# A change to a kernel

A Trainium2 kernel in Tile. Each change is traced through the code before it is run; then its result is given, and at the end why.

## The inputs

From the reference program:

~~~python
D_MODEL = 1024
BATCH = 1
SEQ = 1024
DEPTH = 1
DA_HEADS = 4
DA_HEAD_DIM = 64
DA_V_DIM = 2 * DA_HEAD_DIM
DA_QK_WIDTH = DA_HEADS * 2 * DA_HEAD_DIM
DA_WIDTH = DA_HEADS * DA_V_DIM
Q_BLOCK = 128
HB_HEADS = 4
HB_HEAD_DIM = 64
HB_WIDTH = HB_HEADS * HB_HEAD_DIM
MAX_NEG_LOGIT = 80.0
GC_HEADS = 4
GC_KEY_DIM = 32
GC_VAL_DIM = 64
GC_KEY_WIDTH = GC_HEADS * GC_KEY_DIM
GC_WIDTH = GC_HEADS * GC_VAL_DIM
GC_GATE_RANK = 16
GC_GATE_NORMALIZER = 16.0
CHUNK = 64
N_BRANCH = 3
D_FF = 4 * D_MODEL
N_MOD = 6
EPS = 1e-6
IN_SIZES = (DA_QK_WIDTH, DA_QK_WIDTH, DA_WIDTH,
            HB_WIDTH, HB_WIDTH, HB_WIDTH, HB_WIDTH, HB_WIDTH,
            GC_KEY_WIDTH, GC_KEY_WIDTH, GC_WIDTH, GC_WIDTH,
            GC_GATE_RANK, GC_GATE_RANK,
            N_BRANCH * D_MODEL)
D_IN = (2 * DA_QK_WIDTH + DA_WIDTH + 5 * HB_WIDTH + 2 * GC_KEY_WIDTH + 2 * GC_WIDTH
        + 2 * GC_GATE_RANK + N_BRANCH * D_MODEL)
DEPTH_2 = 2
HEAD_DIM = 64
ROPE_THETA = 500000.0
GRID_W = 64
def setup_inputs(seed=0):
    out = dict(first_inputs(seed))
    for name, value in second_inputs(seed + 1).items():
        if name != "x":
            out[name + "_2"] = value
    return out
def setup_inputs(seed=0):
    import zlib
    import numpy as np
    out = dict(_drawn_inputs(seed))
    spreads = {}
    factors = {'diff_subln_g': 4.325,
     'hgrn_norm_g': 4.165,
     'gla_gate_b': 4.848,
     'gla_norm_g': 4.706,
     'norm_mix_2': 2.85,
     'even_gmlp_norm_2': 4.384,
     'even_b_spatial_2': 4.292,
     'odd_cq_norm_2': 8.0,
     'odd_ckv_norm_2': 8.0,
     'odd_dq_norm_2': 8.0,
     'odd_dk_norm_2': 8.0,
     'final_norm_2': 2.837}
    for name, (base, spread) in spreads.items():
        noise = np.random.default_rng([zlib.crc32(name.encode()), seed]).standard_normal(out[name].shape)
        drawn = base * np.exp(spread * noise) if base else spread * noise
        out[name] = __import__('jax').numpy.asarray(drawn.astype(out[name].dtype))
    for name, factor in factors.items():
        out[name] = (out[name] * factor).astype(out[name].dtype)
    return out
~~~

## The kernel

This version passes the check below. Parts that the changes do not touch are left out, as marked.

~~~python
from contextlib import ExitStack, contextmanager
import concourse.bass as bass
import concourse.tile as tile
from concourse import mybir
F32 = mybir.dt.float32
FR = mybir.dt.float32r
BF = mybir.dt.bfloat16
I32 = mybir.dt.int32
U32 = mybir.dt.uint32
AF = mybir.ActivationFunctionType
ALU = mybir.AluOpType
AX = mybir.AxisListType
# ... lines 13 to 15 left out
NT = 8
# ... lines 17 to 19 left out
class Kern:
# ... lines 21 to 25 left out
    def setup(self, ctx):
        nc, tc, a = self.nc, self.tc, self.a
        self.const = ctx.enter_context(tc.tile_pool(name="const", bufs=1))
# ... lines 29 to 33 left out
        self.W = (self.wp, 2, 2)
# ... lines 35 to 49 left out
    def mm(self, name="mm"):
        return self.psmm.tile([128, 2, 512], F32, name=name, tag="mm")
    def mb(self, name="mb"):
        if self.pss:
            return self.pss.tile([128, 512], F32, name=name, tag="s", bufs=3)
        return self.mm(name)[:, 0, :]
    def pair(self):
        if self.pss:
            return [self.mb(), self.mb()]
        p = self.mm()
# ... lines 60 to 71 left out
    def split_into(self, src, hi, lo, leng=None):
        nc = self.nc
        nc.scalar.activation(hi, src, AF.Copy)
        (nc.gpsimd if leng == "pool" else nc.vector).tensor_tensor(
            lo, src, hi.bitcast(F32), op=ALU.subtract)
# ... lines 77 to 79 left out
    def whalf(self, *srcs, W=None):
        pool, nr, nh, hl = (W or self.W) + ((None,) if len(W or self.W) == 3 else ())
# ... lines 82 to 88 left out
        hi = hl.tile([128, 1024], FR, name="whi", tag="whi", bufs=nh)
        lo = hl.tile([128, 1024], FR, name="wlo", tag="wlo", bufs=nh)
        self.split_into(raw[:, :o], hi[:, :o], lo[:, :o], leng=self.lo_engine())
        return hi, lo
# ... lines 93 to 98 left out
    def w128(self, w, c0, W=None):
        return self.parts(self.whalf(self.wsrc(w, 0, 8, c0, 128), W=W), 128)
    def w256(self, w, c0, W=None):
        r = []
        for g in range(2):
            r += self.parts(self.whalf(self.wsrc(w, 512 * g, 4, c0, 256), W=W), 256)
        return r
    def row(self, src, n, name, pool, bufs=None, off=0):
        kw = {} if bufs is None else {"bufs": bufs}
        t = pool.tile([128, n], F32, name=name, tag=name, **kw)
        self.nc.sync.dma_start(t, dap(src, off, [[0, 128], [1, n]]))
        return t
    def colrow(self, cols, out, n):
        nc = self.nc
        for k0 in range(0, n, 4):
            p = self.tp()
            for k in range(k0, min(n, k0 + 4)):
                nc.tensor.transpose(p[:, k - k0, :], cols[:, k:k + 1].to_broadcast([128, 128]), self.ident)
            m = min(n, k0 + 4) - k0
            nc.scalar.activation(out[:, k0 * 128:(k0 + m) * 128].rearrange("p (k j) -> p k j", k=m),
                                 p[:, :m, :], AF.Copy)
# ... lines 120 to 165 left out
    def cols_T(self, xs, hT, t0, g, sh, pool, by_class=False):
# ... lines 167 to 169 left out
        for k0 in range(0, 8, 4 // n):
# ... lines 171 to 175 left out
            for k in ks:
                pv = p[:, (k - k0) * n:(k - k0 + 1) * n, :].rearrange("p a b -> p (a b)")
                hi, lo = [x[:, k, t0 * 128:t0 * 128 + w] for x in hT]
                if by_class:
                    pv = pv.rearrange("p (t j c) -> p t c j", t=n, c=4)
                    hi, lo = [x.rearrange("p (t c j) -> p t c j", t=n, c=4) for x in (hi, lo)]
                if sh is None and by_class:
# ... lines 183 to 185 left out
                    self.split_into(f, *[x.rearrange("p t c j -> p (t c j)") for x in (hi, lo)], leng="pool")
                elif sh is None:
                    nc.scalar.activation(hi, pv, AF.Copy, scale=g[:, k:k + 1])
                    nc.vector.scalar_tensor_tensor(lo, pv, g[:, k:k + 1], hi.bitcast(F32),
                                                   op0=ALU.mult, op1=ALU.subtract)
                else:
                    f = pool.tile([128, 512], F32, name="ctf", tag="ctf", bufs=2)[:, :w]
                    nc.vector.tensor_scalar(f, pv, g[:, k:k + 1], sh[:, k:k + 1], op0=ALU.mult, op1=ALU.add)
                    self.split_into(f, hi, lo, leng=self.lo_engine())
# ... lines 195 to 205 left out
    def proj_T(self, wl, hT, out, h, k0=0):
        for k, w in enumerate(wl):
            self.mm3(out, w, [x[:, k0 + k, h * 512:(h + 1) * 512] for x in hT], k == 0, k == len(wl) - 1)
    def proj_T2(self, wl, hT, k0=0):
        p = self.mm()
# ... lines 211 to 213 left out
    def proj_N(self, wl, hT, t, out, k0=0):
        for k, w in enumerate(wl):
# ... lines 216 to 222 left out
    def condition(self, pool):
# ... lines 224 to 228 left out
        self.cond = self.const.tile([128, 8], F32, name="cond")
        nc.scalar.activation(self.cond, p[:, 0, 0:8], AF.Silu)
# ... lines 231 to 254 left out
    def ada_sums(self, s, pool, tag, bufs, acc=None):
        nc, a = self.nc, self.a
        begun = acc is not None
        if not begun:
            acc = pool.tile([128, 1024], F32, name="aacc", tag="aacc")
        for k in range(8):
            w = pool.tile([128, 1024], F32, name="wad", tag=tag, bufs=bufs)
            nc.sync.dma_start(w, a["ada_w"][k * 128:(k + 1) * 128, s * 1024:(s + 1) * 1024])
            if k or begun:
                nc.vector.scalar_tensor_tensor(acc, w, self.cond[:, k:k + 1], acc, op0=ALU.mult, op1=ALU.add)
            else:
                nc.vector.tensor_scalar(acc, w, self.cond[:, k:k + 1], None, op0=ALU.mult)
        return acc
    def ada(self, s, pool, tag, bufs, ps):
        nc = self.nc
        acc = self.ada_sums(s, pool, tag, bufs)
        p = ps("pada")
        for j in range(8):
            nc.tensor.matmul(p[:, j:j + 1], acc[:, j * 128:(j + 1) * 128], self.one, start=True, stop=True)
# ... lines 274 to 279 left out
    def q_stack(self, src, pb, dst, scale=1.0):
        nc = self.nc
        ob = 64 - pb
        nc.scalar.activation(dst[pb:pb + 64], src, AF.Copy, scale=scale)
        nc.vector.scalar_tensor_tensor(dst[ob:ob + 64], src, scale, dst[pb:pb + 64].bitcast(F32),
                                       op0=ALU.mult, op1=ALU.subtract)
    def k_stack(self, src, pb, kh, kl, both=True):
        nc = self.nc
        ob = 64 - pb
        nc.scalar.activation(kh[pb:pb + 64], src, AF.Copy)
# ... lines 290 to 304 left out
    def p_transpose(self, e, pt, qi, sp=None):
        nc = self.nc
        for kg in range(2):
# ... lines 308 to 310 left out
            hi, lo = [x[:, :, qi * 128:(qi + 1) * 128] for x in pt[kg]]
            if kg and sp is not None:
                f = sp.tile([128, 4, 128], F32, name="pf", tag="pf", bufs=2)
                nc.scalar.activation(f, p, AF.Copy)
                nc.gpsimd.tensor_scalar(hi, f, 1.0, 0.0, op0=ALU.mult, op1=ALU.add)
                nc.gpsimd.tensor_tensor(lo, f, hi.bitcast(F32), op=ALU.subtract)
            else:
                self.split_into(p, hi, lo)
    def branch_a(self, hT, oa, first):
        nc, tc, a = self.nc, self.tc, self.a
        W = a["w_in"]
        with ExitStack() as ctx:
# ... lines 323 to 330 left out
            nc.vector.tensor_reduce(out=ls[:, 0:2], in_=l2, axis=AX.X, op=ALU.add)
# ... lines 332 to 337 left out
            ones = sp.tile([128, 128], F32, name="ones")
            nc.vector.memset(ones, 1.0)
# ... lines 340 to 343 left out
            for hp in range(2):
                vt = [sp.tile([128, NT, 256], FR, name="dv%d" % i, tag="dv%d" % i) for i in range(2)]
                self.proj_N2(self.w256(W, 1024 + hp * 256) if hp else first, hT, lambda t2, p: self.split_into(
                    p, *[x[:, 2 * t2:2 * t2 + 2, :] for x in vt]), self.mb)
                for h in (2 * hp, 2 * hp + 1):
# ... lines 349 to 351 left out
                    p = self.proj_T2(self.w128(W, h * 128), hT)
                    for i in range(2):
                        self.q_stack(p[64 * i:64 * i + 64], 64 * i, Q[i], -0.125)
                    p = self.proj_T2(self.w128(W, 512 + h * 128), hT)
# ... lines 356 to 358 left out
                    self.diff_head(sp, Q, KK, [x[:, :, (h % 2) * 128:(h % 2) * 128 + 128] for x in vt],
                                   tab, nlam, ones, gcol, oa, h)
    def diff_head(self, sp, Q, KK, V, tab, nlam, ones, gcol, oa, h):
        nc = self.nc
        for qr in range(4):
            pt = self.pt_tiles(sp, 2)
            rc = sp.tile([128, 2], F32, name="drc", tag="drc", bufs=2)
            for qi in range(2):
# ... lines 367 to 369 left out
                for i in range(2):
                    p = self.mm("ps")
# ... lines 372 to 378 left out
                    E.append(e)
# ... lines 380 to 388 left out
            for qi in range(2):
                nc.tensor.transpose(po[:, 256 + 128 * qi:384 + 128 * qi], rc[:, qi:qi + 1].to_broadcast([128, 128]),
# ... lines 391 to 393 left out
            nc.scalar.activation(sq, po[:, 256:512], AF.Copy)
            nc.vector.tensor_tensor(o, po[:, :256], sq, op=ALU.mult)
            nc.scalar.activation(sq, o, AF.Square)
            nc.tensor.matmul(po[:, :256], ones, sq, start=True, stop=True)
# ... lines 398 to 421 left out
    def softplus_neg_abs(self, z, sp, bias=None):
# ... lines 423 to 431 left out
    def cumsums(self, la, lb):
        nc = self.nc
        one = self.one.to_broadcast([128, 128])
# ... lines 435 to 439 left out
    def scan_group(self, sp, q, kf, kb, cf, cb, V, nh, escale, out):
# ... lines 441 to 444 left out
        def products(xk, xq, done):
            for h in range(nh):
                p = self.mm("pA").rearrange("p a (c j) -> p (a c) j", j=128)
# ... lines 448 to 453 left out
        products(xk, q, lambda h, p: nc.scalar.activation(A[h], p, AF.Copy))
        L = 64
        while L >= 1:
# ... lines 457 to 459 left out
            rf = f[:, :, 0, L - 1:L].to_broadcast([128, n, L])
            rb = b[:, :, 1, 0:1].to_broadcast([128, n, L])
# ... lines 462 to 475 left out
            m = self.lmask[L][:, None, :].to_broadcast([128, 8, 128])
# ... lines 477 to 480 left out
        for d, (k, cum, e) in enumerate(((kf, cf, 127), (kb, cb, 0))):
            kd = sp.tile([128, 1024], F32, name="xk", tag="xk", bufs=2)
            last = ch(cum)[:, :, e:e + 1]
            nc.vector.tensor_tensor(ch(kd), last.to_broadcast([128, 8, 128]), ch(cum), op=ALU.subtract)
# ... lines 485 to 487 left out
            for g in range(2):
# ... lines 489 to 491 left out
                nc.scalar.activation(kn[:, 4 * g:4 * g + 4, :], p, AF.Copy)
# ... lines 493 to 499 left out
            for i, c in enumerate(order[:-1]):
                if i % per == 0:
                    p = self.mm("pS").rearrange("p a (c j) -> p (a c) j", j=nv)
# ... lines 503 to 511 left out
            S.append(s)
            QD.append(qd)
        for j in range(nh // 2):
            p = self.mm("pO").rearrange("p a (c j) -> p (a c) j", j=128)
# ... lines 516 to 527 left out
    def head_norm_gate(self, sp, p, gcol, gate, dst, row):
# ... lines 529 to 537 left out
        nc.gpsimd.tensor_tensor(sq, sq, gate, op=ALU.mult)
        nc.sync.dma_start(dst[row:row + 128, :], sq)
    def proj_V(self, w, hT, V):
        self.proj_N2(w, hT, lambda t2, p: self.nc.vector.tensor_copy(V[:, 2 * t2:2 * t2 + 2, :], p), self.mb)
    def branch_b(self, hT, dst):
        nc, tc, a = self.nc, self.tc, self.a
        W = a["w_in"]
        with tc.tile_pool(name="hb", bufs=1) as sp:
# ... lines 546 to 553 left out
            self.proj_V(self.w256(W, 2304), hT, V)
            for i in range(2):
                q = sp.tile([128, 1024], F32, name="hq", tag="hq")
                sg = sp.tile([128, 1024], F32, name="hg", tag="hg")
                p = self.proj_T2(self.w128(W, 1536 + 128 * i), hT)
                nc.scalar.activation(q, p, AF.Silu)
                nc.vector.tensor_scalar(q, q, 0.125, None, op0=ALU.mult)
                p = self.proj_T2(self.w128(W, 2560 + 128 * i), hT)
# ... lines 562 to 564 left out
                for d in range(2):
                    k = sp.tile([128, 1024], F32, name="hk%d" % d, tag="hk%d" % d)
                    l = sp.tile([128, 1024], F32, name="hl%d" % d, tag="hl%d" % d)
                    kk.append(k)
                    la.append(l)
                    z = self.proj_T2(self.w128(W, 1792 + 256 * d + 128 * i), hT)
# ... lines 571 to 583 left out
    def branch_c(self, hT, dst, mid):
        nc, tc, a = self.nc, self.tc, self.a
        W = a["w_in"]
        with tc.tile_pool(name="gc", bufs=1) as sp:
# ... lines 588 to 593 left out
            p = self.mm("plr")
            wl = self.parts(self.whalf(self.wsrc(W, 0, 8, 3584, 32)), 32, n=8)
# ... lines 596 to 599 left out
            p = self.proj_T2(self.w128(W, 2816), hT)
            nc.scalar.activation(q, p, AF.Copy, scale=32.0 ** -0.5)
            k_ = sp.tile([128, 1024], F32, name="gk")
            p = self.proj_T2(self.w128(W, 2944), hT)
# ... lines 604 to 606 left out
            for d in range(2):
                b = self.col("gla_gate_b", d)
                p = self.mm("pz")
# ... lines 610 to 616 left out
                la.append(l)
            self.cumsums(*la)
            V = sp.tile([128, 8, 256], F32, name="gv")
            self.proj_V(self.w256(W, 3072), hT, V)
            sD = self.dram.tile([256, 1024], F32, name="sD")
            for j in range(2):
                sg = sp.tile([128, 1024], F32, name="gg", tag="gg")
                pg = self.proj_T2(self.w128(W, 3328 + 128 * j), hT)
# ... lines 625 to 654 left out
    def gate_cols(self, hT, gD, j, sp, W):
        nc = self.nc
        wl = self.w128(self.a["w_in"], 3616 + j * 128, W=W)
        s = sp.tile([128, 1024], F32, name="gst", tag="gst", bufs=2)
        for h in range(2):
            p = self.pj()
            self.proj_T(wl, hT, p, h)
            nc.scalar.activation(s[:, h * 512:(h + 1) * 512], p, AF.Copy)
# ... lines 663 to 667 left out
    def merge_ab(self, oT, gD, mD, sp, sf):
        nc = self.nc
        for j in range(8):
            wl = self.parts(self.whalf(self.up("w_up_a", 4, j), self.up("w_up_b", 2, j)), 128, n=6)
            acc = None
            for br, k0, nk in ((0, 0, 4), (1, 4, 2)):
                i = (2 * j + br) % 8
                if i < 4:
                    G = sp.tile([128, 1024], F32, name="gG", tag="gab", bufs=4)
                else:
                    n = "whi" if i < 6 else "wlo"
                    G = sf.tile([128, 1024], FR, name=n, tag=n, bufs=2).bitcast(F32)
# ... lines 680 to 686 left out
                if acc is not None:
                    nc.gpsimd.tensor_tensor(G, G, acc, op=ALU.add)
                acc = G
            nc.sync.dma_start(mD[j * 128:(j + 1) * 128, :], acc)
# ... lines 691 to 703 left out
    def out_proj(self, T, w, xin, xout, gt, sp, fin, n, W):
        nc = self.nc
        X = []
        self.exp_ln_table()
        ws = [self.w256(w, 0, W)]
        for t2 in range(4):
            x = sp.tile([128, 2, 1024], F32, name="xo", tag="xo", bufs=4)
            nc.sync.dma_start(x, dap(xin, 2 * t2 * 128 * 1024, [[1024, 128], [128 * 1024, 2], [1, 1024]]))
            X.append(x)
        for g in range(4):
            cs = slice(g * 256, (g + 1) * 256)
            def evac(t2, p):
                x = X[t2][:, :, cs]
                if gt is None:
                    nc.vector.tensor_tensor(x, p, x, op=ALU.add)
                else:
                    y = sp.tile([128, 2, 256], F32, name="xy", tag="xy", bufs=1)
                    nc.vector.tensor_tensor(y, p, gt[:, None, cs].to_broadcast([128, 2, 256]), op=ALU.mult)
                    nc.gpsimd.tensor_tensor(x, x, y, op=ALU.add)
                if g == 3:
                    nc.sync.dma_start(dap(xout, 2 * t2 * 128 * 1024, [[1024, 128], [128 * 1024, 2], [1, 1024]]), X[t2])
                    if t2 % n == n - 1:
                        fin(2 * (t2 + 1 - n), [X[i][:, u, :] for i in range(t2 + 1 - n, t2 + 1) for u in range(2)])
            self.proj_N2(ws.pop() if g == 0 else self.w256(w, g * 256, None if g % 2 else W), T, evac, self.mb)
    def norm_cols(self, xs, hT, t0, g, sh, sp):
        nc = self.nc
        n = len(xs)
        st = sp.tile([128, 2 * n], F32, name="nst", tag="nst", bufs=4)
        for u in range(n):
            self.ssq(xs[u], st[:, u:u + 1], sp.tile([128, 1024], F32, name="sqs", tag="sqs", bufs=2))
        self.rstd(st[:, 0:n], 1024, st[:, n:2 * n])
        for u in range(n):
            nc.vector.tensor_scalar(xs[u], xs[u], st[:, n + u:n + u + 1], None, op0=ALU.mult)
        self.cols_T(xs, hT, t0, g, sh, sp)
    def mlp(self, hT, Y, sp, W2, gt, xin, last):
        nc, a = self.nc, self.a
        w1, w2 = a["mlp_w1"], a["mlp_w2"]
        def hidden(b):
            r = []
            for i in range(2):
                p = self.proj_T2(self.w128(w1, b * 256 + i * 128), hT)
                s = sp.tile([128, 1024], F32, name="ms", tag="ms", bufs=2)
                t = [sp.tile([128, 1024], FR, name="mr%d" % j, tag="mr%d" % j, bufs=4) for j in range(2)]
                nc.scalar.activation(s, p, AF.Relu)
                nc.gpsimd.tensor_tensor(s, s, s, op=ALU.mult)
                self.split_into(s, *t)
                r.append(t)
            return r
        r = hidden(0)
        for b in range(16):
            nxt = hidden(b + 1) if b < 15 else None
            if b == 15:
                ready = last()
            wl = [self.whalf(self.wsrc(w2, b * 256 + i * 128, 1, 0, 1024), W=W2) for i in range(2)]
            for t in range(NT):
                p = self.mm("py")
                for h in range(2):
                    for i in range(2):
                        self.mm3(p[:, h, :], [x[:, t * 128:(t + 1) * 128] for x in r[i]],
                                 [x[:, h * 512:(h + 1) * 512] for x in wl[i]], i == 0, i == 1)
                pv = p.rearrange("p a b -> p (a b)")
                y = Y[:, t, :]
                if b == 0:
                    nc.scalar.activation(y, pv, AF.Copy)
                elif b < 15:
                    nc.vector.tensor_tensor(y, pv, y, op=ALU.add)
                if b == 14:
                    x = sp.tile([128, 1024], F32, name="ms", tag="ms", bufs=2)
                    nc.sync.dma_start(x, xin[t * 128:(t + 1) * 128, :])
                    nc.vector.tensor_tensor(y, y, gt, op=ALU.mult)
                    nc.gpsimd.tensor_tensor(y, y, x, op=ALU.add)
                elif b == 15:
                    n = "mr%d" % (1 - t // 2 % 2)
                    x = sp.tile([128, 1024], FR, name=n, tag=n, bufs=4).bitcast(F32)
                    nc.vector.tensor_tensor(x, pv, gt, op=ALU.mult)
                    (nc.gpsimd if t >= 2 else nc.vector).tensor_tensor(y, y, x, op=ALU.add)
                    ready(t, x)
            r = nxt
    def norm_mod(self, xin, gname, hT, sp, weights):
        nc, a = self.nc, self.a
        X = [[sp.tile([128, 1024], F32, name=n, tag=n, bufs=4) for n in ("xt", "xn")] for _ in range(NT)]
        G, sh = [sp.tile([128, 1024], F32, name=n) for n in ("mG", "msh")]
        ones = sp.tile([128, 128], F32, name="mones")
        nc.vector.memset(ones, 1.0)
        self.condition(sp)
        acc = [sp.tile([128, 1024], F32, name="macc%d" % i) for i in range(3)]
        for i, src in ((1, dap(a["ada_b"], 1024, [[0, 1], [1, 1024]])), (2, dap(a[gname], 0, [[0, 1], [1, 1024]])),
                       (0, dap(a["ada_b"], 0, [[0, 1], [1, 1024]]))):
            nc.gpsimd.memset(acc[i], 0.0)
            nc.sync.dma_start(acc[i][0:1, :], src)
        def row(x):
            p = self.mm()
            for h in range(2):
                nc.tensor.matmul(p[:, h, :], ones, x[:, h * 512:(h + 1) * 512], start=True, stop=True)
            return p.rearrange("p a b -> p (a b)")
# ... lines 799 to 807 stand in the diff
                w = weights()
            for u in range(2):
                x, xn = X[t0 + u]
                nc.sync.dma_start(x, xin[(t0 + u) * 128:(t0 + u + 1) * 128, :])
                self.ssq(x, st[:, u:u + 1], xn)
            self.rstd(st[:, 0:2], 1024, st[:, 2:4])
            for u in range(2):
                x, xn = X[t0 + u]
                nc.vector.scalar_tensor_tensor(xn, x, st[:, 2 + u:3 + u], G, op0=ALU.mult, op1=ALU.mult)
                (nc.gpsimd if t0 else nc.vector).tensor_tensor(xn, xn, sh, op=ALU.add)
                for k in (0, 4):
                    p = self.tp()
                    for v in range(4):
                        nc.tensor.transpose(p[:, v, :], xn[:, (k + v) * 128:(k + v + 1) * 128], self.ident)
                    self.split_into(p, *[y[:, k:k + 4, (t0 + u) * 128:(t0 + u + 1) * 128] for y in hT])
        self.vectors(sp)
        return w
    def mlp_tail(self, Y, fg, x2, g2, h, sp):
        nc = self.nc
        T = []
        def ready(t, x):
            T.append((t, Y[:, t, :], x))
            n = len(T)
            if n < 2:
                return
            st = sp.tile([128, 4 * n], F32, name="tst", tag="tst", bufs=2)
            for u, (t, y, x) in enumerate(T):
                nc.scalar.activation(x, y, AF.Square, accum_out=st[:, u:u + 1])
            self.rstd(st[:, 0:n], 1024, st[:, n:2 * n])
            for u, (t, y, x) in enumerate(T):
                nc.vector.scalar_tensor_tensor(y, y, st[:, n + u:n + u + 1], fg, op0=ALU.mult, op1=ALU.mult)
                nc.sync.dma_start(x2[t * 128:(t + 1) * 128, :], y)
                nc.scalar.activation(x, y, AF.Square, accum_out=st[:, 2 * n + u:2 * n + u + 1])
            self.rstd(st[:, 2 * n:3 * n], 1024, st[:, 3 * n:4 * n])
            for u, (t, y, x) in enumerate(T):
                r = st[:, 3 * n + u:3 * n + u + 1]
                if u < 1:
                    nc.scalar.activation(x, y, AF.Copy, scale=r)
                else:
                    nc.vector.tensor_scalar(x, y, r, None, op0=ALU.mult)
            self.cols_T([x for t, y, x in T], h, T[0][0], g2, None, sp, True)
            T.clear()
        return ready
    def attn_head(self, sp, scores, V, dst, row, exp_scale, tab=None):
        nc = self.nc
        for qr in range(4):
            pt = self.pt_tiles(sp, 3 if tab is None else 2)
            rc = sp.tile([128, 2], F32, name="arc", tag="arc", bufs=2)
            for qi in range(2):
                t = qr * 2 + qi
                st = sp.tile([128, 2], F32, name="ast", tag="ast", bufs=4)
                p = self.mm("ps")
                scores(p, t)
                pv = p.rearrange("p a b -> p (a b)")
                e = sp.tile([128, 1024], F32, name="e", tag="e", bufs=2 if tab is None else 3)
                if tab is not None:
                    nc.vector.tensor_tensor_reduce(
                        out=e, in0=pv, in1=tab[:, 896 - 128 * t:1920 - 128 * t],
                        scale=1.0, scalar=3.0e38, op0=ALU.add, op1=ALU.min, accum_out=st[:, 0:1])
                    pv = e
                else:
                    nc.vector.tensor_reduce(out=st[:, 0:1], in_=pv, axis=AX.X, op=ALU.min)
                    if exp_scale != 1.0:
                        nc.vector.tensor_scalar(st[:, 0:1], st[:, 0:1], exp_scale, None, op0=ALU.mult)
                nc.scalar.activation(e, pv, AF.Exp, bias=st[:, 0:1], scale=-exp_scale, accum_out=st[:, 1:2])
                nc.vector.reciprocal(rc[:, qi:qi + 1], st[:, 1:2])
                self.p_transpose(e, pt, qi, sp)
            po = self.po()
            for k in range(8):
                v = V(k)
                x = pt[k // 4]
                nc.tensor.matmul(po[:, :256], v, x[0][:, k % 4, :], start=k == 0, stop=False)
                nc.tensor.matmul(po[:, :256], v, x[1][:, k % 4, :], start=False, stop=k == 7)
            for qi in range(2):
                nc.tensor.transpose(po[0:64, 256 + 128 * qi:384 + 128 * qi], rc[:, qi:qi + 1].to_broadcast([128, 64]),
                                    self.ident)
            t = sp.tile([64, 2, 256], F32, name="fo", tag="fo", bufs=1)
            nc.scalar.activation(t[:, 0, :], po[64:128, :256], AF.Copy)
            nc.scalar.activation(t[:, 1, :], po[0:64, 256:512], AF.Copy)
            nc.vector.tensor_tensor(t[:, 0, :], po[0:64, :256], t[:, 0, :], op=ALU.add)
            nc.gpsimd.tensor_tensor(t[:, 0, :], t[:, 0, :], t[:, 1, :], op=ALU.mult)
            t = t[:, 0, :]
            nc.sync.dma_start(dst[row:row + 64, qr * 256:(qr + 1) * 256], t)
    def rope_N(self, sp, x1, x2, cos, sin, pool=False, free=None):
# ... lines 892 to 943 left out
    def even_gmlp(self, hT, w, dst, sp, W2):
        nc, a = self.nc, self.a
        zz = []
        for i in range(2):
# ... lines 948 to 950 left out
            zz.append(z)
# ... lines 952 to 954 left out
        grow = self.row(a["even_gmlp_norm_2"], 256, "zg", sp)
# ... lines 956 to 960 left out
        nc.vector.tensor_reduce(out=ss, in_=v32(sq), axis=AX.X, op=ALU.add)
        self.rstd(ss, 64, rs)
        nc.vector.tensor_tensor(v32(vv), v32(vv), rs[:, :, None].to_broadcast([128, 32, 64]), op=ALU.mult)
        nc.gpsimd.tensor_tensor(vv, vv, grow[:, None, :].to_broadcast([128, NT, 256]), op=ALU.mult)
        ws = sp.tile([128, 4, 128], F32, name="zws")
        for c in range(4):
            nc.sync.dma_start(ws[32 * c:32 * c + 32], dap(a["even_w_spatial_2"], 128 * c,
# ... lines 968 to 970 left out
        ws, br = self.by_class(ws, sp, "zwc"), self.by_class(br[:, None, :], sp, "zbq")[:, 0, :]
        p = self.tp("pws")
        for g in range(4):
            nc.tensor.transpose(p[:, g, :], ws[:, g, :], self.ident)
# ... lines 975 to 985 left out
        for i in range(2):
            o = sp.tile([128, 1024], F32, name="zo", tag="zo", bufs=1)
            for g in range(2):
# ... lines 989 to 991 left out
                nc.scalar.activation(o[:, g * 512:(g + 1) * 512].rearrange("p (t j c) -> p t c j", t=4, c=4),
                                     p.rearrange("p t (c j) -> p t c j", c=4), AF.Copy)
# ... lines 994 to 998 left out
    def even_attn(self, hT, w, dst, s1, W2, between, last):
        nc, a = self.nc, self.a
        cs = []
        for i in range(2):
# ... lines 1003 to 1006 left out
            cs.append(t[:, :, None, :].to_broadcast([128, NT, 4, 8]))
# ... lines 1008 to 1023 left out
        def stacks(pair):
            Q, K, kl, x, wl, p = [], [], [], [], [], []
            made.append((Q, K, kl))
            def project(j):
# ... lines 1028 to 1033 left out
                if j % 4 == 0:
                    x.append(s1.tile([128, 4, 2, 128], F32, name="eqk", tag="eqk", bufs=2))
                if u == 0:
                    p.append(self.pj())
# ... lines 1038 to 1041 left out
                nc.scalar.activation(y.rearrange("p t a b -> p (t a b)"), p.pop(), AF.Copy)
# ... lines 1043 to 1056 left out
        def v_steps(q):
            wl, ps = [], []
            def part(j):
# ... lines 1060 to 1062 left out
                if u == 0:
                    ps.append(self.mb())
# ... lines 1065 to 1078 left out
        def plan(unit, n, *steps):
            for i, f in enumerate(steps):
                order.setdefault(max(unit + n * i, 0), []).append(f)
# ... lines 1082 to 1114 left out
        def turned(e, order):
            p = self.tp("pt")
            for y, (t, k) in enumerate(order):
# ... lines 1118 to 1121 left out
        def fold(po, o, b):
# ... lines 1123 to 1125 left out
            nc.scalar.activation(o, y, AF.Copy)
            nc.vector.tensor_tensor(o, x, o, op=ALU.add)
        def attn(h, Q, K, kl, before):
# ... lines 1129 to 1174 left out
            def factors():
# ... lines 1176 to 1180 left out
                nc.vector.tensor_tensor(y, p[:, 0, 0:64].rearrange("p (c k t) -> p k c t", c=4, k=2),
                                        part[:, None, None, :].to_broadcast([128, 2, 4, 8]), op=ALU.mult)
                s = s2.tile([128, 4, 8], F32, name="sw", tag="sw")
                mA, zA, mn, d = [s[:, i] for i in range(4)]
                nc.vector.tensor_reduce(out=s[:, 0:2], in_=y.rearrange("p k c (g t) -> p k (c g) t", g=2), axis=AX.X, op=ALU.add)
# ... lines 1186 to 1195 left out
                for i, m in enumerate((mA, mB)):
                    nc.vector.tensor_tensor(r[:, i], m, d, op=ALU.mult)
                f.append(r)
            def join(u):
                r = f[0]
                if not u:
                    f.append(s2.tile([64, 8, 128], F32, name="oO", tag="oO"))
# ... lines 1203 to 1205 left out
                for i, (y, d) in enumerate(((a, a), (B[:, cs], o))):
                    p, n = self.tp("pr"), 64 + 64 * i
                    for x in range(4):
                        te.transpose(p[0:n, x, :], r[:, i, 4 * u + x:4 * u + x + 1].to_broadcast([128, n]), self.ident)
# ... lines 1210 to 1227 left out
    def moe_in(self, i, sp, hD, lg):
        nc, a = self.nc, self.a
        g = self.row(a["norm_ffn_2"], 1024, "eg", sp, off=i * 1024)
# ... lines 1231 to 1233 left out
        nc.vector.tensor_tensor(wr, wr, gc[:, :, None].to_broadcast([128, 8, 16]), op=ALU.mult)
        st = sp.tile([128, NT, 4], F32, name="nst")
        def half(t, h, x, p):
# ... lines 1237 to 1242 left out
            if h:
                nc.scalar.activation(ht, pt, AF.Copy)
# ... lines 1245 to 1248 left out
        def whole(t, x, p):
# ... lines 1250 to 1254 left out
            sm = sp.tile([128, 4], F32, name="sm", tag="sm", bufs=2)
            nc.vector.tensor_reduce(out=sm[:, 0:1], in_=l, axis=AX.X, op=ALU.max, negate=True)
            nc.scalar.activation(l, l, AF.Exp, bias=sm[:, 0:1], accum_out=sm[:, 1:2])
            nc.vector.reciprocal(sm[:, 2:3], sm[:, 1:2])
            nc.vector.tensor_scalar(l, l, sm[:, 2:3], None, op0=ALU.mult)
            xn = sp.tile([128, 1024], F32, name="xn", tag="xn", bufs=2)
            nc.vector.scalar_tensor_tensor(xn, x, s[:, 3:4], g, op0=ALU.mult, op1=ALU.mult)
            nc.sync.dma_start(hD[t * 128:(t + 1) * 128, :], xn)
        return half, whole
    def route_consts(self, sp):
        r = {}
        for nm, shape, d in (("same_expert", [2, 128], BF), ("bit_pairs", [15, 4], I32), ("one_to_128", [128], BF),
                             ("token", [3 * NT], BF)):
            r[nm] = sp.tile([128] + shape, d, name=nm)
            self.nc.sync.dma_start(r[nm], self.a[nm])
        return r
    def top_c(self, aff, sp, cs):
        nc = self.nc
        ta = lambda n, s, d=F32: sp.tile([128] + s, d, name=n, tag=n)
        el, jt = cs["same_expert"], cs["bit_pairs"]
        cnt, nn = ta("cnt", [4], BF), ta("nn", [2], BF)
        nc.vector.memset(cnt, 16.0)
        p = self.tp("pat")
        nc.tensor.transpose(p[:, 0, :], aff.rearrange("p t e -> p (t e)"), self.ident)
        at = ta("at", [128])
        nc.vector.tensor_copy(at, p[:, 0, :])
        ah = ta("ah", [128], BF)
        nc.vector.tensor_copy(ah, at.bitcast(BF)[:, 1::2])
        msk = [ta("msk%d" % i, [128], BF) for i in range(3)]
        cur = jt[:, 0, :].bitcast(F32)
        for r in range(15):
            for j in range(1, 4):
                nc.vector.tensor_scalar(msk[j - 1], ah if r < 7 else at, cur[:, j:j + 1], None, op0=ALU.is_ge, op1=ALU.add,
                                        accum_out=cnt[:, j:j + 1])
            p = self.po()
            nc.tensor.matmul(p[:, 0:4], el[:, 0, :], cnt, start=True, stop=True)
            n = 4 if r < 14 else 1
            nx = sp.tile([128, 4, 4], F32, name="nx", tag="nx", bufs=2)[:, 0:n]
            if r < 14:
                nc.vector.tensor_tensor(nx.bitcast(I32), cur.bitcast(I32)[:, None, :].to_broadcast([128, 4, 4]),
                                        jt[:, r + 1, :, None].to_broadcast([128, 4, 4]), op=ALU.bitwise_or)
            else:
                nc.vector.tensor_copy(nx, cur[:, None, :])
            nc.vector.scalar_tensor_tensor(nx, p[:, None, 0:4].to_broadcast([128, n, 4]), 128.0, nx,
                                           op0=ALU.is_ge, op1=ALU.mult)
            cur = sp.tile([128, 4], F32, name="cand", tag="cand", bufs=2)
            nc.vector.tensor_reduce(out=cur[:, 0:n], in_=nx, axis=AX.X, op=ALU.max)
        sc = [ta("sc%d" % i, [128]) for i in range(2)]
        for i, op in enumerate((ALU.is_gt, ALU.is_equal)):
            nc.vector.tensor_scalar(msk[i], at, cur[:, 0:1], None, op0=op, op1=ALU.add, accum_out=nn[:, i:i + 1])
        p = self.po()
        nc.tensor.matmul(p[:, 0:2], el[:, 1, :], nn, start=True, stop=False)
        nc.tensor.matmul(p[:, 1:2], el[:, 0, :], nn[:, 0:1], start=False, stop=True)
        for i in range(2):
            nc.vector.tensor_tensor_scan(sc[i], msk[i], msk[i], 0.0, op0=ALU.add, op1=ALU.bypass)
        for i in range(2):
            nc.vector.scalar_tensor_tensor(sc[i], sc[i], p[:, i:i + 1], msk[i], op0=ALU.add, op1=ALU.mult)
        nc.vector.tensor_tensor(sc[0], sc[0], sc[1], op=ALU.add)
        p = self.tp("psl")
        nc.tensor.transpose(p[:, 0, :], sc[0], self.ident)
        slot = ta("slot", [NT, 16], BF)
        nc.vector.tensor_copy(slot, p[:, 0, :].rearrange("p (t e) -> p t e", t=NT))
        return slot
    def moe(self, i, xD, hD, lg, sp, sr, cs, W, finish):
        nc, a = self.nc, self.a
        io, tk = cs["one_to_128"], cs["token"]
        val = sr.tile([128, NT, 16, 6], BF, name="val")
        for k in range(3):
            nc.gpsimd.tensor_copy(val[:, :, :, 3 + k], tk[:, k * NT:(k + 1) * NT, None].to_broadcast([128, NT, 16]))
        rest = [lg] + [sr.tile([128, NT, 16], F32, name="rest%d" % k) for k in range(2)]
        for k in range(3):
            nc.gpsimd.tensor_copy(val[:, :, :, k], rest[k])
            if k < 2:
                nc.gpsimd.tensor_tensor(rest[k + 1], rest[k], val[:, :, :, k], op=ALU.subtract)
        slot = self.top_c(lg, sr, cs)
        def route(e):
            oh = sp.tile([128, NT, 128], BF, name="oh", tag="oh", bufs=2)
            nc.vector.tensor_tensor(oh, io[:, None, :].to_broadcast([128, NT, 128]),
                                    slot[:, :, e:e + 1].to_broadcast([128, NT, 128]), op=ALU.is_equal)
            p = self.pj()
# ... lines 1335 to 1348 stand in the diff
            x = pool.tile([128, 1024], F32, name="wraw", tag="wraw", bufs=bufs)
            nc.sync.dma_start(x, dap(a[nm], chunk * 128 * 1024, [[1024, 128], [1, 1024]]))
            return x
# ... lines 1352 to 1357 stand in the diff
            xT = [sp.tile([128, 8, 128], FR, name="xe%d" % j, tag="xe%d" % j, bufs=2) for j in range(2)]
            for kg in range(2):
                p = self.tp("pxe")
                for k in range(4):
                    nc.tensor.transpose(p[:, k, :], xg[:, (kg * 4 + k) * 128:(kg * 4 + k + 1) * 128], self.ident)
                self.split_into(p, xT[0][:, kg * 4:kg * 4 + 4, :], xT[1][:, kg * 4:kg * 4 + 4, :])
            return xT
        def up(e, xT, p, j):
            nm = ("moe_w_gate_2", "moe_w_up_2")[j]
            for kg in range(4):
                wl = weights(nm, (i * 16 + e) * 4 + kg)
                for k in range(2):
                    kk = 2 * kg + k
                    self.mm3(p[:, j, :], (xT[0][:, kk, :], xT[1][:, kk, :]), wl[k], kk == 0, kk == 7)
        def hidden(p):
            s = sp.tile([128, 512], F32, name="es", tag="es", bufs=2)
            nc.scalar.activation(s, p[:, 0, :], AF.Silu)
            nc.vector.tensor_tensor(s, p[:, 1, :], s, op=ALU.mult)
            sT = sp.tile([128, 4, 128], F32, name="se", tag="se", bufs=2)
            p = self.tp("pse")
            for k in range(4):
                nc.tensor.transpose(p[:, k, :], s[:, k * 128:(k + 1) * 128], self.ident)
            nc.scalar.activation(sT, p, AF.Copy)
            return sT
        def down(e, sT):
            p = self.mm("pd")
            for k in range(4):
                w = raw("moe_w_down_2", (i * 16 + e) * 4 + k)
                for h in range(2):
                    nc.tensor.matmul(p[:, h, :], sT[:, k, :], w[:, h * 512:(h + 1) * 512], start=k == 0, stop=k == 3)
            return p
        def tile():
            return W[0].tile([128, 1024], F32, name="wraw", tag="wraw", bufs=W[1])
        def add(e):
            off, gate, _ = r[e]
            y = self.wp.tile([128, 1024], FR, name="whi", tag="whi", bufs=2).bitcast(F32)
            nc.scalar.activation(y, share[e].rearrange("p a b -> p (a b)"), AF.Copy, scale=gate[:, 0:1])
            nc.gpsimd.indirect_dma_start(out=xD, out_offset=off, in_=y, in_offset=None, compute_op=ALU.add)
        def rows(e):
            x = tile()
            nc.gpsimd.indirect_dma_start(out=x, out_offset=None, in_=xD, in_offset=r[e][0])
            return x
        r, share = [route(0), route(1)], {}
        xT = tokens(r[0][2])
        for e in range(16):
            if e:
                sT = hidden(p)
            nxt = tokens(r[e + 1][2]) if e < 15 else None
            if e < 14:
                r.append(route(e + 2))
            p = self.mm("pgu")
            up(e, xT, p, 0)
            if e == 15 and finish:
                share[14] = down(14, sT)
            up(e, xT, p, 1)
            if e and e - 1 not in share:
                share[e - 1] = down(e - 1, sT)
                add(e - 1)
            xT = nxt
        if finish:
            f = finish(share, add, rows, r, tile)
            next(f)
            sT = hidden(p)
            share[15] = down(15, sT)
            for _ in f:
                pass
        else:
            share[15] = down(15, hidden(p))
            add(15)
    def rms_N(self, sp, x, n, g, sq=None):
        nc = self.nc
        a = x.shape[1]
        if sq is None:
            sq = sp.tile([128, a * n], F32, name="rsq", tag="qn")
        sq = sq.rearrange("p (a n) -> p a n", a=a)
        ss = sp.tile([128, a], F32, name="rnss", tag="rnss%d" % a)
        rs = sp.tile([128, a], F32, name="rnrs", tag="rnrs%d" % a)
        nc.gpsimd.tensor_tensor(sq, x, x, op=ALU.mult)
        nc.vector.tensor_reduce(out=ss, in_=sq, axis=AX.X, op=ALU.add)
        self.rstd(ss, n, rs)
        nc.vector.tensor_tensor(x, x, rs[:, :, None].to_broadcast([128, a, n]), op=ALU.mult)
        nc.gpsimd.tensor_tensor(x, x, g, op=ALU.mult)
    def odd_proj(self, hT, w, cc, dd, W2):
        for i, (c0, lo) in enumerate(((0, 0), (160, 256), (416, 416), (672, 672), (928, 928))):
# ... lines 1442 to 1444 left out
            self.proj_N2(self.w256(w, c0, W2 if i % 2 else None), hT, lambda t2, p: self.nc.scalar.activation(
                d[:, 2 * t2:2 * t2 + 2, o:o + 256 - (lo - c0)], p[:, :, lo - c0:], AF.Copy), self.mb)
    def rope_tab(self, sp, name, half, nh, free=None):
        nc = self.nc
        r = []
        for i in range(2):
# ... lines 1451 to 1455 left out
            r.append(t[:, :, None, :].to_broadcast([128, NT, nh, half]))
        return r
    def odd_c_in(self, cc, sp):
        a = self.a
        for nm, o, n in (("odd_cq_norm_2", 0, 256), ("odd_ckv_norm_2", 256, 128)):
            g = self.row(a[nm], n, nm, sp)
            for t in range(0, NT, 4):
                self.rms_N(sp, cc[:, t:t + 4, o:o + n], n, g[:, None, :].to_broadcast([128, 4, n]))
        kr = cc[:, :, 384:416].rearrange("p t (h c) -> p t h c", h=1)
        self.rope_N(sp, kr[:, :, :, 0:16], kr[:, :, :, 16:32], *self.rope_tab(sp, "rope_odd", 16, 1))
    def odd_c(self, cc, dst, sc, sp, meanwhile):
# ... lines 1467 to 1477 left out
        for gq in range(2):
# ... lines 1479 to 1483 left out
            for i in range(2):
                nc.scalar.activation(KT[i][0][64:96, sl], pv, AF.Copy)
# ... lines 1486 to 1490 left out
        def stacks(qn, wk, h):
            K = KT[h % 2]
            Q = [sp.tile([128, 1024], FR, name="cq%d" % j, tag="Q", bufs=4) for j in range(2)]
            for gq in range(2):
# ... lines 1495 to 1499 left out
                nc.scalar.activation(Q[0][0:96, sl], pv, AF.Copy, scale=-1.0)
# ... lines 1501 to 1517 left out
        for hg in range(2):
# ... lines 1519 to 1521 left out
            for t in range(NT):
                p = self.pj()
                self.proj_N(wq, cT, t, p[:, 0:384])
                nc.scalar.activation(qn[:, t, :], p[:, 0:384], AF.Copy)
# ... lines 1526 to 1542 left out
    def odd_d_in(self, dd, V, sp, free):
# ... lines 1544 to 1548 left out
        tabs = [self.rope_tab(None, nm, 16, 10, free[:, 640 + 256 * j:896 + 256 * j])
                for j, nm in enumerate(("rope_row", "rope_col"))]
# ... lines 1551 to 1583 left out
    def program(self, ctx):
        nc, tc, a = self.nc, self.tc, self.a
        self.setup(ctx)
        for n, r, c in (("w_in", 1024, 6688), ("ada_w", 1024, 6144), ("w_up_a", 512, 1024), ("w_up_b", 256, 1024),
# ... lines 1588 to 1615 left out
        sp = opn("ad")
        for s in range(2, 6):
            self.ada(s, sp, "wad", 2, self.po)
# ... lines 1619 to 1621 left out
        def mid():
            W = (sf, 1, 2)
            for j in range(24):
                self.gate_cols(h, gD, j, sf, W)
            cls("h1")
            oT.append([opn("ot%d" % i, "right").tile([128, 6, 1024], FR, name="oT%d" % i) for i in range(2)])
# ... lines 1628 to 1632 left out
        sp = opn("op")
# ... lines 1634 to 1638 left out
        sp = opn("wo")
        gt = sp.tile([128, 1024], F32, name="gt")
        self.colrow(self.mod[:, 16:24], gt, 8)
        g, sh = self.mod_cols("norm_mlp_g", 3, 4, "gf")
        H = []
        def fin(t0, xs):
# ... lines 1645 to 1647 left out
            self.norm_cols(xs, H, t0, g, sh, sp)
# ... lines 1649 to 1652 left out
        sp = opn("ml")
# ... lines 1654 to 1688 left out
        sp = opn("n3", "right")
        self.norm_T(x3, self.row(a["norm_mix_2"], 1024, "ng", sp, off=1024), h, sp)
# ... lines 1691 to 1698 left out
        sp = opn("oc", "right")
# ... lines 1700 to 1705 left out
        def finish(share, add, rows, r, tile):
            out, g = a["out"], tile()
            nc.sync.dma_start(g, dap(a["final_norm_2"], 0, [[0, 128], [1, 1024]]))
            X = [tile() for _ in range(NT)]
            for t, x in enumerate(X):
                nc.sync.dma_start(x, x5[t * 128:(t + 1) * 128, :])
            for t in range(0, NT, 4):
# ... lines 1713 to 1715 left out
                self.norm_tiles(X[t:t + 4], g, xn)
                for u, x in enumerate(xn):
# ... lines 1718 to 1728 left out
    def w_rows(self, name, hl):
        w = self.a[name]
        return [self.parts(self.whalf(self.wsrc(w, 128 * k, 1, 0, 1024), W=(self.wp, 2, 8, hl)), 512)
                for k in range(8)]
    def out_moe(self, i, wl, hl, src, late, xin, xD, hD, opn, cls, banks, finish, side):
# ... lines 1734 to 1738 left out
        sp = opn("eo", side)
        half, whole = self.moe_in(i, sp, hD, lg)
        ks = [k for k in range(8) if k != late] + [late]
        for t in range(NT):
# ... lines 1743 to 1767 left out
            whole(t, x, pr)
# ... lines 1769 to 1782 left out
def even_bands():
# ... lines 1784 to 1787 left out
    for t, starts in ((0, (0, 16)), (1, (16, 48)), (7, (208, 224))):
# ... lines 1789 to 1793 left out
        r.append(np.where((d <= 64) & new, np.float32(0), np.float32(1e30)).reshape(128, 256))
    d = np.arange(128)[:, None] + 128 - np.arange(384)[None]
    n = (np.abs(d) <= 64).astype(np.float32) + (d % 4 == 0)
    r.append(np.where(n > 0, -np.log(np.maximum(n, 1)), 1e30))
# ... lines 1798 to 1803 left out
_INS = ["x", "c", "ada_w", "ada_b", "norm_mix_g", "norm_mlp_g", "w_in", "diff_lambda", "diff_subln_g",
# ... lines 1805 to 1844 left out
~~~

## The check

Each version is built for the chip and then run in the instruction-level simulator with its race detector on. The run must end, and the outputs must be finite and agree with the reference within bounds. A version can fail by a data race, a semaphore race, a deadlock, NaN or inf, wrong values, a read of memory that it has not written, or a refusal by the build. The simulator fills memory that was never written with NaN and refuses most reads of bytes that still belong to an earlier tile. Tile gives a tile its slot at its first write; tiles of one tag take their slots in the order in which the code first writes them, while other ready work may be reordered; a deadlock over slots is found when the kernel is built.

## Change 1, to the kernel above

~~~diff
--- before.py
+++ after.py
@@ -799,9 +799,17 @@
         self.ada_sums(1, sp, "wad", 15, acc[1])
         nc.scalar.activation(sh, row(acc[2]), AF.Copy)
         nc.vector.scalar_tensor_tensor(G, row(acc[1]), 1.0, sh, op0=ALU.add, op1=ALU.mult)
-        self.ada_sums(0, sp, "wad", 15, acc[0])
+        p = self.mm()
+        ws = [acc[0]]
+        for k in range(8):
+            ws.append(sp.tile([128, 1024], F32, name="wad", tag="wad", bufs=15))
+            nc.sync.dma_start(ws[-1], a["ada_w"][k * 128:(k + 1) * 128, 0:1024])
+        for k, w in enumerate(ws):
+            c = self.cond[:, k - 1:k].to_broadcast([128, 128]) if k else ones
+            for h in range(2):
+                nc.tensor.matmul(p[:, h, :], c, w[:, h * 512:(h + 1) * 512], start=k == 0, stop=k == 8)
         self.exp_ln_table()
-        nc.scalar.activation(sh, row(acc[0]), AF.Copy)
+        nc.scalar.activation(sh, p.rearrange("p a b -> p (a b)"), AF.Copy)
         for t0 in range(0, NT, 2):
             st = sp.tile([128, 4], F32, name="nst", tag="nst", bufs=4)
             if t0 == 2:
@@ -1335,14 +1343,14 @@
             for t in range(NT):
                 nc.tensor.matmul(p[:, 0:6], oh[:, t, :], val[:, t, e, :], start=t == 0, stop=t == NT - 1)
             idx = sp.tile([128, 1], I32, name="idx", tag="idx", bufs=4)
-            gate = sp.tile([128, 2], F32, name="gate", tag="gate", bufs=4)
-            nc.vector.tensor_reduce(out=gate, in_=p[:, 0:6].rearrange("p (a b) -> p a b", a=2), axis=AX.X, op=ALU.add)
-            nc.vector.tensor_copy(idx, gate[:, 1:2])
+            gate = sp.tile([128, 1], F32, name="gate", tag="gate", bufs=4)
+            nc.vector.tensor_reduce(out=idx, in_=p[:, 3:6], axis=AX.X, op=ALU.add)
+            nc.vector.tensor_reduce(out=gate, in_=p[:, 0:3], axis=AX.X, op=ALU.add)
             off = bass.IndirectOffsetOnAxis(ap=idx, axis=0)
             xg = self.wp.tile([128, 1024], F32, name="wraw", tag="wraw", bufs=2)
             nc.gpsimd.indirect_dma_start(out=xg, out_offset=None, in_=hD, in_offset=off)
             return off, gate, xg
-        n = [0]
+        n = [0, 0]
         def raw(nm, chunk):
             pool, bufs = (W[0], W[1]) if n[0] % (W[1] + W[3]) < W[1] else (W[2], W[3])
             n[0] += 1
@@ -1352,6 +1360,9 @@
         def weights(nm, chunk):
             x = raw(nm, chunk)
             hi, lo = [W[2].tile([128, 1024], FR, name=y, tag=y, bufs=W[4]) for y in ("whi", "wlo")]
+            if n[1] < W[4]:
+                n[1] += 1
+                nc.gpsimd.tensor_copy(hi[:, 0:1].bitcast(F32), slot[:, 0, 0:1])
             self.split_into(x, hi, lo)
             return self.parts((hi, lo), 512)
         def tokens(xg):
~~~

### Trace

1. The diff by place.
   - Hunk 1 (`norm_mod`) replaces `ada_sums(0, ...)` plus `row(acc[0])` by one PSUM tile `p` (tag "mm", two banks), eight `wad` tiles (tag "wad", bufs 15) and 18 fp32 matmuls. `sh` is then copied from `p`.
   - Hunk 2a (`route`) makes `gate` `[128, 1]` instead of `[128, 2]`. Two `tensor_reduce` calls read `p[:, 3:6]` and `p[:, 0:3]`, and `idx` (I32) is written directly.
   - Hunk 2b makes `n` a list of two counters.
   - Hunk 3 (`weights`) adds a GpSimd `tensor_copy` from `slot[:, 0, 0:1]` into `hi[:, 0:1].bitcast(F32)` for the first `W[4]` calls.

2. Hunk 1, arithmetic. The old path formed acc[p, n] = base[p, n] + sum over k of `cond[p, k] * w_k[p, n]`, then summed over p with `ones`. In the new path trip k=0 has `w = acc[0]` and `c = ones`, giving sum over p of base. Base is zero by `nc.gpsimd.memset(acc[i], 0.0)` except row 0, which the DMA fills from `ada_b` at offset 0.
   - Trip k=1 has stationary `self.cond[:, 0:1]` broadcast to 128 columns and moving `ws[1]`, loaded from rows 0:128. Out[m, n] = sum over p of cond[p, 0] * w_0[p, n].
   - Trip k=5 pairs cond column 4 with rows 512:640.
   - Trip k=8 pairs column 7 with rows 896:1024.
   
   In `ada_sums` column k meets rows `k * 128`, the same pairing, and the columns 0:1024 are those of s=0. Every row m carries the same value, as `row` gave. The sums agree apart from rounding order, in fp32 operands on both sides.

3. Hunk 1, PSUM flags. `p[:, 0, :]` and `p[:, 1, :]` are 512 fp32 each, one 2 KiB bank each. Does the start of h=1 clear the bits of h=0? The Trainium skill's PSUM page says that `first_mm` clears only the bank containing the output, on the quadrants written. The two halves are in different banks, so interleaving h=0 and h=1 keeps two independent groups. `start=k == 0` occurs once per bank and `stop=k == 8` at the last trip, `len(ws)` being 9. The group therefore begins with an overwrite and adds eight times.

4. Hunk 1, operands. `cond`, `ones`, `acc[0]` and `wad` are all F32. Partition dimension is 128 on each; the broadcast steps 0 along the free dimension only. Is a zero-step stationary operand acceptable? The partition step stays one row, which is what the skill asks of dim 0, and later dims are element steps. `colrow` feeds `cols[:, k:k + 1].to_broadcast([128, 128])` in a transpose, so such a pattern reaches TensorE already, with the data in the lhsT role. The moving width 512 is at the limit and matches `row`.

5. Hunk 1, slots of "wad". `ada_sums(1)` writes 8 tiles; the new loop writes 8 more, numbers 9 to 16. Slots: 15. Tile 16 takes the slot of tile 1, which the first `scalar_tensor_tensor` of `ada_sums(1)` releases. That instruction needs `cond` and `acc[1]`, both produced earlier and neither dependent on tile 16. Tiles 9 to 15 are held until PE reads them, and nothing earlier in PE order needs tile 16: the `row(acc[2])` and `row(acc[1])` matmuls need only `ones`, `acc[2]`, `acc[1]`. The eight x loads that follow use other tags. No cycle arises.

6. Hunk 1, PSUM tile slots. `p` takes its slot at the k=0 matmul, after the two `row` tiles are written. Those are released by the Copy into `sh` and by the `G` operation. `G` reads `sh` before the second Copy overwrites it; Tile tracks that write-after-read. The Copy of `p` in turn releases it. Buffer count of `psmm` is in unprinted lines, but never more than these sequential tiles is required at once.

7. Hunk 1, Python names. `w` becomes a loop variable before `w = weights()`. The t0 loop reaches `t0 == 2`, so `w` is rebound before `return w`. `h`, `c`, `p`, `ws` are not read later under an old meaning: the loop below rebinds `p = self.tp()`, and `row` has its own `p` and `h`.

8. Hunk 2a, values. `val[..., 0:3]` holds the gate parts and `val[..., 3:6]` the token parts, so `p[:, 0:3]` sums to the gate and `p[:, 3:6]` to the row. Before, `a=2` split six columns in these same halves: `gate[:, 0:1]` from 0:3 and `gate[:, 1:2]` from 3:6. The new halves are not swapped. `idx` gets the sum converted to int32; VectorE computes in fp32, exact below 2^24, and token numbers are under 1024. The earlier `tensor_copy(idx, gate[:, 1:2])` made the same conversion as a separate step.

9. Hunk 2a, legality. Does an add reduction into an I32 output meet a low-precision check? The output is 4 bytes wide and integer; the Trainium skill does not state such a rule for `tensor_reduce`. It does say that accumulator reads reject int32, but that concerns the accumulator read instruction, and `tensor_reduce` here has no `accum_out`. `top_c` already sums with `op1=ALU.add` into BF `cnt` through `accum_out`, narrower than I32, so a general check on non-fp32 sums would have to be lifted there; whether that lift covers `tensor_reduce` stands in unprinted lines. This remains a residual risk, not a fault shown.

10. Hunk 2a, readers. `add` uses `gate[:, 0:1]`, inside the new shape. `rows` uses `r[e][0]`. The body of `finish` is partly left out; a read of column 1 there cannot be excluded but has no purpose, since that column held the row number. Both reduces read one PSUM input each, on one engine, after the last matmul by Tile's dependency.

11. Hunk 3, memory. `slot` is `[128, NT, 16]` BF, so `slot[:, 0, 0:1]` is `[128, 1]`, fully written by the `tensor_copy` ending `top_c`. GpSimd reads and writes SBUF only. The dtype conversion BF to F32 is an ordinary copy. The value in `hi[:, 0:1]` is then overwritten by `nc.scalar.activation(hi, src, AF.Copy)` over all 1024 columns, so the seed never reaches a matmul. The write-after-write across GpSimd and ScalarE is in one tile, which Tile orders.

12. Hunk 3, fp32r. The column is first written through an F32 view, and PE reads FR. The last writer before PE is the activation with FR output, covering the column. A check tracing the actual producer finds that one.

13. Hunk 3, deadlock. `hi` now takes its slot at the GpSimd copy. The copy needs `slot`, hence `lg` and `top_c`, none of which uses a "whi" or "wlo" tile in the printed lines. `route(0)`, `route(1)` and `tokens` already precede the first `weights` call and need `slot` too. With `n[1]` going 0 to `W[4]`, each seeded call is a first pass over the "whi" slots, so no seed waits on a matmul of this phase. The first `add`, with its GpSimd scatter, comes later in the code. No earlier GpSimd work waits for these tiles.

14. Weighing. Every place closes on printed lines. The riskiest new access is the direct I32 reduction from PSUM, whose range and columns match `val[:, :, :, 3 + k]`. Next is the seed of `hi`, covered by the full activation in `split_into`. The forecast is that the version will pass, with the remaining doubt on a builder check of the integer reduction.

Verdict before the run: it passes the check (chance of passing: 86 in 100).

### Result

The version was refused by the build.

~~~text
ValueError: Not accumulating in float32! This might be a precision bug. Fix or silence `with nc.allow_low_precision(reason=...):`
  line 1695, in program: self.out_moe(0, *T, eD, 5, x2, x3, h4, opn, cls, banks, None, "left")
  line 1787, in out_moe: self.moe(i, xD, hD, lg, opn("mo", side), sr, cs, (mx, 18, mw, 8, 4), finish)
  line 1411, in moe: r, share = [route(0), route(1)], {}
  line 1347, in route: nc.vector.tensor_reduce(out=idx, in_=p[:, 3:6], axis=AX.X, op=ALU.add)
~~~

## Trying a fix

The build refuses an accumulation whose output is not float32, at `nc.vector.tensor_reduce(out=idx, in_=p[:, 3:6], axis=AX.X, op=ALU.add)`, line 1347, reached through `route(0)` at line 1411. `idx` is I32. Before change 1 the reduction wrote the F32 tile `gate`, and `tensor_copy` converted its second column; the new line makes the accumulator's output the index itself. Step 9 met this check but dismissed it on an analogy with `accum_out`. A repair must sum the three parts in fp32 and convert only the finished value. `tensor_scalar` does that elementwise: the input and two per-partition scalars are F32, with conversion at the I32 output. It keeps the index to one instruction and the narrow `gate`; a wider F32 tile and a copy would undo both.

~~~diff
--- before.py
+++ after.py
@@ -1345,5 +1345,5 @@
             idx = sp.tile([128, 1], I32, name="idx", tag="idx", bufs=4)
             gate = sp.tile([128, 1], F32, name="gate", tag="gate", bufs=4)
-            nc.vector.tensor_reduce(out=idx, in_=p[:, 3:6], axis=AX.X, op=ALU.add)
+            nc.vector.tensor_scalar(idx, p[:, 3:4], p[:, 4:5], p[:, 5:6], op0=ALU.add, op1=ALU.add)
             nc.vector.tensor_reduce(out=gate, in_=p[:, 0:3], axis=AX.X, op=ALU.add)
             off = bass.IndirectOffsetOnAxis(ap=idx, axis=0)
~~~

No reduction writes an integer now; `gate` is F32. The sum of columns 3, 4 and 5 is a token number below 1024, exact in fp32. The Trainium skill's PSUM page does not count pointer scalars as tensor inputs, and `top_c` already takes one from PSUM. The new risk is a dtype rule for an I32 output here. The seed in `weights`, not yet built when the refusal came, could hide a second fault. Passing is likelier. Chance of passing: 82 in 100.

The patched version was refused by the build.

~~~text
DOES NOT COMPILE: [INTERNAL_ERROR] [NCC_INLA001] Unhandled exception with message: === BIR verification failed ===
Reason: Instruction output is consumed by FP32r matmult I-21209 but is not rounded to FP32r
Instruction: I-21206
Opcode: TensorCopy
Instruction Source: (TensorCopy: I-21206)Source Kernel "kernel:"File "kernel.py",line 1365
Output index: 0
Argument AP:
Access Pattern: [[1024,128],[1,1]]
Offset: 0
Memory Location: {whi_21204}@SB<0,163808>(128x4096)#Internal DebugInfo: <whi_21204||[128, 1024]>
[cut]
~~~

### A second try, on top of the first

The first fault is gone: the build passed the integer reduction and now shows a second that it hid. The message, cut at its end, names TensorCopy I-21206 at line 1365, output 0, a pattern of 128 partitions by one element in `whi_21204`. That is the seed change 1 put in `weights`: `nc.gpsimd.tensor_copy(hi[:, 0:1].bitcast(F32), slot[:, 0, 0:1])`. The tile `hi` is FR and feeds matmul I-21209, but the bitcast makes this write plain F32. Step 12 counted only the last writer; the refusal names this earlier one although `split_into` rewrites the column. The seed must itself write FR. The form `p_transpose` uses, a GpSimd `tensor_scalar` by 1.0 and 0.0 into an FR tile, does so and keeps the wait on `slot`.

~~~diff
--- before.py
+++ after.py
@@ -1363,5 +1363,5 @@
             if n[1] < W[4]:
                 n[1] += 1
-                nc.gpsimd.tensor_copy(hi[:, 0:1].bitcast(F32), slot[:, 0, 0:1])
+                nc.gpsimd.tensor_scalar(hi[:, 0:1], slot[:, 0, 0:1], 1.0, 0.0, op0=ALU.mult, op1=ALU.add)
             self.split_into(x, hi, lo)
             return self.parts((hi, lo), 512)
~~~

Both writers of `hi` in `weights` now have an FR output, which is what the message asks for. The engine, the byte range and the dependence on `slot` stay, so slots and order are unchanged. The new part is a BF input where `p_transpose` gives F32; the value is overwritten by `split_into` before any matmul. No run in the simulator has yet been reached, so a fault in hunk 1 or in the `tensor_scalar` into `idx` could still appear. Chance of passing: 86 in 100.

The patched version passed the check.

The run confirms both repairs together under the check; neither was run alone, and the patched version was not run on a chip. For the check both faults are cured: a `tensor_scalar` forms the index sum, and the seed writes FR. Nothing of the change is given up. The seed's value reaches no matmul with or without the second repair, since `split_into` rewrites its column, so that repair meets the build's rule and changes no result. The first try's "A repair must sum the three parts in fp32" is too strict: the message also offers `nc.allow_low_precision`. The second try's "the build passed the integer reduction" is inexact: none remained there. That `p` is F32 rests on the left-out `pj`.

## Why change 1 failed

Two build rules decide the case, both taken from the messages: a `tensor_reduce` with `op=ALU.add` may not have a non-float32 output unless `nc.allow_low_precision` is given, and a TensorCopy whose output an FP32r matmul consumes has to write it rounded to FP32r, even if a later write covers those bytes. Before the change the F32 `gate` and the absence of any seed kept these lines clear.

On a chip. The build refuses this version, so no program exists and nothing reaches a chip.

The trace in hindsight. Step 9 visited the right line and asked the right question, but left it as "a residual risk, not a fault shown", and step 14 ranked a pass above it. Step 14's "Every place closes on printed lines" was false, since step 9 had left this very place to unprinted lines. Step 9 took the `op1=ALU.add` into BF `cnt` as a sign that a general check would have been lifted in `top_c`; that form is a `tensor_scalar` with `accum_out`, not a `tensor_reduce`, and its lines show no lift. Every printed `tensor_reduce` with `op=ALU.add` in the older code writes an F32 tile wherever its declaration is printed, as the old `gate` did. The removed F32 step was a hint at the rule, not a proof of it.

Step 12 was false too: "A check tracing the actual producer finds that one" supposes that only the last writer is judged. The second message refuses the seed although `split_into` covers its column afterwards.

To carry over. When an edit folds a sum and a dtype conversion into one `tensor_reduce` with `op=ALU.add`, check the dtype of `out`: the builder refuses an output that is not float32 unless `nc.allow_low_precision` surrounds it, however exact the numbers are. When an edit adds a `tensor_copy` into bytes of a tile that an FP32r matmul reads, give that write an FR output too, even if a later write covers it.
